# A change to a kernel

A Trainium2 kernel in raw Bass. Each change is traced through the code before it is run; then its result is given, and at the end why.

## The inputs

From the reference program:

~~~python
D_MODEL = 1024
BATCH = 1
SEQ = 1024
DEPTH = 1
N_ATT_HEADS = 8
ATT_HEAD_DIM = 128
KV_LORA = 256
IDX_HEADS = 8
IDX_DIM = 64
TOPK_MAX = 256
Q_BLOCK = 128
N_RET_HEADS = 4
RET_QK_DIM = 128
RET_V_DIM = 256
RET_CHUNK = 128
N_GROUPS = 4
EXPERTS_PER_GROUP = 4
N_EXPERTS = N_GROUPS * EXPERTS_PER_GROUP
EXPERT_FF = 256
TOP_K_EXPERTS = 2
EPS = 1e-6
ATT_Q_W = N_ATT_HEADS * ATT_HEAD_DIM
RET_QK_W = N_RET_HEADS * RET_QK_DIM
RET_V_W = N_RET_HEADS * RET_V_DIM
SPLITS = (ATT_Q_W, KV_LORA, IDX_HEADS * IDX_DIM, IDX_DIM, IDX_HEADS,
          RET_QK_W, RET_QK_W, RET_V_W, RET_V_W, D_MODEL, D_MODEL)
IN_WIDTH = sum(SPLITS)
kernel_name = "hybrid_dsa_retention_hmoe_block"
_drawn_inputs = setup_inputs
def setup_inputs(seed: int = 0) -> dict:
    key = jax.random.key(seed)
    ks = jax.random.split(key, 24)
    L = DEPTH
    f32 = jnp.float32
    def nrm(k, shape, fan_in):
        return jax.random.normal(k, shape, f32) * (fan_in ** -0.5)
    def gain(k, shape):
        return 1.0 + 0.02 * jax.random.normal(k, shape, f32)
    return {
        "x": jax.random.normal(ks[0], (BATCH, SEQ, D_MODEL), f32),
        "norm1_g": gain(ks[1], (L, D_MODEL)),
        "w_in": nrm(ks[2], (L, D_MODEL, IN_WIDTH), D_MODEL),
        "kv_norm_g": gain(ks[3], (L, KV_LORA)),
        "w_kv_up": nrm(ks[4], (L, KV_LORA, 2 * ATT_HEAD_DIM), KV_LORA),
        "q_norm_g": gain(ks[5], (L, ATT_HEAD_DIM)),
        "k_norm_g": gain(ks[6], (L, ATT_HEAD_DIM)),
        "idx_k_norm_g": gain(ks[7], (L, IDX_DIM)),
        "ret_norm_g": gain(ks[8], (L, N_RET_HEADS, RET_V_DIM)),
        "w_att_branch": nrm(ks[9], (L, ATT_Q_W, D_MODEL), ATT_Q_W),
        "w_ret_branch": nrm(ks[10], (L, RET_V_W, D_MODEL), RET_V_W),
        "w_out": nrm(ks[11], (L, D_MODEL, D_MODEL), D_MODEL),
        "norm2_g": gain(ks[12], (L, D_MODEL)),
        "w_group_router": nrm(ks[13], (L, D_MODEL, N_GROUPS), D_MODEL),
        "b_group_router": 0.01 * jax.random.normal(ks[14], (L, N_GROUPS), f32),
        "w_expert_router": nrm(ks[15], (L, D_MODEL, N_EXPERTS), D_MODEL),
        "b_expert_router": 0.01 * jax.random.normal(ks[16], (L, N_EXPERTS), f32),
        "w_exp_gate": nrm(ks[17], (L, N_EXPERTS, D_MODEL, EXPERT_FF), D_MODEL),
        "w_exp_up": nrm(ks[18], (L, N_EXPERTS, D_MODEL, EXPERT_FF), D_MODEL),
        "w_exp_down": nrm(ks[19], (L, N_EXPERTS, EXPERT_FF, D_MODEL), EXPERT_FF),
    }
def setup_inputs(seed=0):
    import zlib
    import numpy as np
    out = dict(_drawn_inputs(seed))
    spreads = {}
    factors = {'kv_norm_g': 4.135,
     'q_norm_g': 4.737,
     'k_norm_g': 7.95,
     'ret_norm_g': 21.436,
     'b_group_router': 15.638,
     'b_expert_router': 45.068,
     'norm2_g': 6.763}
    for name, (base, spread) in spreads.items():
        noise = np.random.default_rng([zlib.crc32(name.encode()), seed]).standard_normal(out[name].shape)
        drawn = base * np.exp(spread * noise) if base else spread * noise
        out[name] = __import__('jax').numpy.asarray(drawn.astype(out[name].dtype))
    for name, factor in factors.items():
        out[name] = (out[name] * factor).astype(out[name].dtype)
    return out
~~~

## The kernel

This version passes the check below. Parts that the changes do not touch are left out, as marked.

~~~python
from contextlib import ExitStack
import numpy as np
import concourse.bass as bass
from concourse import mybir
ALU = mybir.AluOpType
ACT = mybir.ActivationFunctionType
F32 = mybir.dt.float32
F32R = mybir.dt.float32r
I32 = mybir.dt.int32
U32 = mybir.dt.uint32
X = mybir.AxisListType.X
P = 128
S = 1024
D = 1024
NT = S // P
KT = D // P
HA, DH = 8, 128
# ... lines 18 to 20 left out
HR, DK, DV = 4, 128, 256
NG, EPG, NE, FF = 4, 4, 16, 256
# ... lines 23 to 25 left out
BANK = 512
# ... lines 27 to 82 left out
class Banks:
# ... lines 84 to 87 left out
        self.at = {}
    def use(self, name, bank, n=1):
        before = sorted({self.released[b] for b in range(bank, bank + n)} - {None})
        self.count[bank] += 1
        for b in range(bank, bank + n):
            self.released[b] = (bank, self.count[bank])
        self.at[name] = (bank, self.count[bank], before)
    def col(self, name):
        return self.at[name][0] * BANK
    def wait_free(self, eng, name):
        for b, n in self.at[name][2]:
            eng.wait_ge(self.free[b], n)
    def wait_full(self, eng, name):
        eng.wait_ge(self.full[self.at[name][0]], self.at[name][1])
    def wait_read(self, eng, name):
        eng.wait_ge(self.free[self.at[name][0]], self.at[name][1])
    def filled(self, inst, name):
        inst.then_inc(self.full[self.at[name][0]], 1)
    def read(self, inst, name):
        inst.then_inc(self.free[self.at[name][0]], 1)
# ... lines 108 to 120 left out
        self.n, self.half, self.parity = n, n // 2, n % 2
# ... lines 122 to 131 left out
def program(nc, w, scratch, out):
    ctx = ExitStack()
    with ctx:
        def sem(name):
            return ctx.enter_context(nc.semaphore(name))
# ... lines 137 to 148 left out
        small = sb("small", [P, 512])
# ... lines 150 to 157 left out
        n_hi = sb("n_hi", [P, KT, S], F32R)
        n_lo = sb("n_lo", [P, KT, S], F32R)
        NR, NH = 4, 4
# ... lines 161 to 163 left out
        w_hi = [sb(f"w_hi{i}", [P, BANK], F32R) for i in range(NH)]
        w_lo = [sb(f"w_lo{i}", [P, BANK], F32R) for i in range(NH)]
# ... lines 166 to 196 left out
        ro = r1t("ro", [P, NT, DV], 11008)
        gate = r1t("gate", [P, NT, 2 * DV], 13056)
        rT = r1t("rT", [P, S], 17408)
        rT_odd = [sb("rT_odd0", [P, BANK], at=up_at), r1t("rT_odd1", [P, BANK], 18432)]
# ... lines 201 to 214 left out
        c11_kept = r1t("c11_kept", [P, 4, BANK], 13312)
        prob = [r1t(f"prob{i}", [P, S], 4096 + i * S) for i in range(4)]
        pT = r1t("pT", [P, NT, 2, 4 * P], 8192)
# ... lines 218 to 266 left out
        q_dram, att_dram, ret_dram = scratch["q"], scratch["att"], scratch["ret"]
# ... lines 268 to 273 left out
        hi_ready, lo_ready, chunk_used = sem("hi_ready"), sem("lo_ready"), sem("chunk_used")
# ... lines 275 to 282 left out
        sT_done, state_done, ret_stored = sem("sT_done"), sem("state_done"), sem("ret_stored")
        o_mu, o_var, o_rstd, o_done = sem("o_mu"), sem("o_var"), sem("o_rstd"), sem("o_done")
# ... lines 285 to 307 left out
        def cols(src, c0, n, at=0):
# ... lines 309 to 359 left out
        ga, gb = number["ga"] * KT, number["gb"] * KT
        products = [("gb", 0), ("gb", 1)] + [(name, g) for name in REST for g in range(2)]
# ... lines 362 to 368 left out
        for c, (i, k) in enumerate(chunks):
# ... lines 370 to 372 left out
            elif k == KT - 1:
# ... lines 374 to 380 left out
        bk = Banks(full, free)
        def use_block(name):
            for b in range(8):
                bk.use((name, b), b)
        for k in range(KT):
            bk.use(("xT", 0, k), k)
        for b in range(4):
            bk.use(("kv", b), b)
        for k in range(KT):
            bk.use(("xT", 1, k), 4 + k % 4)
        for b in range(4, 8):
            bk.use(("kv", b), b)
        use_block("qi")
        for j in range(2):
            for half in range(2):
                bk.use(("cT", j, half), 2 * j + half)
        for half in range(2):
            bk.use(("kiT", half), 4 + half)
        for i in range(4):
            bk.use(("kvu", i), i)
        KT_TILE = 6
        for t in range(2, NT):
            if t == KT_TILE:
                for half in range(2):
                    bk.use(("kT", half), 6 + half)
            for h in range(HI):
                bk.use(("idx", t, h), 2 * ((h + (3 if t < KT_TILE else 0)) % 4), 2)
        def use_phase1(h):
            for half in range(2):
                bk.use(("krow", h, half), half)
            for half in range(2):
                bk.use(("sc", h, half), 2 + half)
            for i in range(4):
                bk.use(("kvs", h, i), 4 + i)
        def use_phase2(h):
            for i in range(4):
                bk.use(("ro", h, i), i)
# ... lines 418 to 424 stand in the diff
            if name == "ga":
                for g in range(2):
                    bk.use(("qT", 0, g), 2 + g)
            for f in range(4):
                bk.use((name, 4 + f), 4 + f)
# ... lines 430 to 436 stand in the diff
        STEPS = NT * HA
# ... lines 438 to 459 stand in the diff
        for t in range(NT):
            bk.use(("wo0", t), t)
        for t in range(4):
            bk.use(("wo1a", t), t)
        for t in range(NT):
            bk.use(("hT", t, 0), 4 + t % 4)
        for t in range(4, NT):
            bk.use(("wo1b", t), t)
        for t in range(4):
            bk.use(("hT", t, 1), t % 2)
        for g in range(2):
            bk.use(("rt", g), 2 + g)
        for t in range(4, NT):
            bk.use(("hT", t, 1), t % 2)
        bk.use(("lgt",), 4)
        bk.use(("rank",), 6)
        bk.use(("token",), 7)
        bk.use(("p_slot",), 6)
        B_XT, B_GU, B_AT, B_Y = 0, 2 * BANK, 3 * BANK, 4 * BANK
        def bank(name, n=BANK):
            c = bk.col(name)
            return ps[:, c:c + n]
        def used(c):
            if isinstance(used_at[c], int):
                return chunk_used, used_at[c]
# ... lines 485 to 492 left out
        block = ctx.enter_context(nc.Block())
        @block.sync
        def _(sp):
            def load_chunk(c):
                for slot_at, piece, _, before in raws[c]:
                    if before >= 0:
                        sp.wait_ge(lo_ready, before + 1)
# ... lines 500 to 507 left out
            for c in range(ga + 4):
# ... lines 509 to 513 left out
            def load_q(t):
                if t >= 2:
                    bk.wait_full(sp, ("qT", t - 2, 1))
# ... lines 517 to 519 left out
                bk.wait_full(sp, ("ro", HR - 2 + t, 3))
                rows = qrow[t][:].rearrange("p h d -> p (h d)")[:, 0:(1 + t) * BANK]
                sp.dma_start(rows, q_dram[t * P:(t + 1) * P, 0:(1 + t) * BANK]).then_inc(q_in[t], 16)
            sp.wait_ge(q0_stored, 16 * NT)
            load_q(0)
            for c in range(ga + 4, ga + KT):
# ... lines 526 to 528 left out
            for c in range(gb, gb + NR - 1):
                load_chunk(c)
            load_q(2)
            kept_rows = [n2_dram[i * 4 * P:(i + 1) * 4 * P, 0:BANK].rearrange("(f p) s -> p f s", p=P) for i in range(2)]
            for f in range(4):
                bk.wait_read(sp, ("ga", f))
            sp.dma_start(kept_rows[0], u1_kept[:]).then_inc(u1_out, 16)
            for f in range(4):
                bk.wait_read(sp, ("ga", 4 + f))
            sp.dma_start(kept_rows[1], c11_kept[:]).then_inc(c11_out, 16)
            for t in range(NT):
                if t + 3 < NT:
                    load_q(t + 3)
                if t == NT - 1:
                    bk.wait_read(sp, ("lg", HA * (NT - 1) - 1))
                    for c in range(gb + NR - 1, gb + NR + NH - 1):
                        load_chunk(c)
                for g in range(2):
                    bk.wait_read(sp, ("pv", t, g))
                sp.dma_start(att_dram.rearrange("(h p) s -> p h s", p=P)[:, :, t * P:(t + 1) * P],
# ... lines 549 to 551 left out
            load_chunk(gb + KT - 1)
# ... lines 553 to 556 left out
            for c in range(gb + KT, number["ba0"] * KT):
                load_chunk(c)
            sp.wait_ge(ret_stored, 48 * HR)
            for n, (name, k) in enumerate(act_chunks):
# ... lines 561 to 563 left out
                else:
                    sp.wait_ge(lo_ready, (number["m7"] + 1) * KT)
                src = att_dram if name[:2] == "ba" else ret_dram
# ... lines 567 to 578 left out
            def load_weights(b, j, e, **new):
                if j == 2:
                    rows = w["w_down"][bass.ds(e * FF, FF), :].rearrange("(p k) n -> p (k n)", p=P)
                    sp.dma_start(e_raw[b][2][:], rows, **new).then_inc(ew_in[b][2], 16)
                    return
                for at, src in ((0, w["w_gate"]), (FF, w["w_up"])):
                    rows = src[bass.ds(e * D, D), :].rearrange("(p k) f -> p (k f)", p=P)[:, j * 1024:(j + 1) * 1024]
                    sp.dma_start(e_raw[b][j][:, at * 4:at * 4 + 1024], rows, **new).then_inc(ew_in[b][j], 16)
# ... lines 587 to 626 left out
        @block.tensor
        def _(pe):
            mm, tr = nc.tensor.matmul, nc.tensor.transpose
            def three(out, a, b, first, last, skip=False):
                mm(out, a[0], b[0], start=first, stop=False, skip_group_check=skip)
                mm(out, a[0], b[1], start=False, stop=False, skip_group_check=skip)
                return mm(out, a[1], b[0], start=False, stop=last, skip_group_check=skip)
            def turn_q(t, g):
                pe.wait_ge(q_scaled, t + 1)
                bk.wait_free(pe, ("qT", t, g))
# ... lines 637 to 657 stand in the diff
                            bk.wait_free(pe, (name, b))
                        fs, ts = slice(f * P, (f + 1) * P), slice(q[1] * BANK, (q[1] + 1) * BANK)
                        at = 4 * q[0] + k % 4
                        last = three(bank((name, b)), (w_hi[c % NH][:, fs], w_lo[c % NH][:, fs]), (n_hi[:, at, ts], n_lo[:, at, ts]),
                                     starts and k % 4 == 0, k % 4 == 3, skip=True)
                        if k % 4 == 3:
                            bk.filled(last, (name, b))
                        elif f == 3:
                            last.then_inc(chunk_used, 1)
            def gemm(name):
# ... lines 668 to 673 left out
                for k in range(KT):
                    c = i * KT + k
                    pe.wait_ge(lo_ready, c + 1)
# ... lines 677 to 679 left out
                    wh, wl = w_hi[c % NH], w_lo[c % NH]
                    for b in range(8):
# ... lines 682 to 685 left out
                        if kind == "R":
                            t = slice(b * P, (b + 1) * P)
                            last = three(o[:, :width], (n_hi[:, k, t], n_lo[:, k, t]),
                                         (wh[:, :width], wl[:, :width]), f, l)
                        elif kind in ("C", "A") or b < 4:
                            fs = slice(b // 2 * P, (b // 2 + 1) * P)
                            ts = slice(b % 2 * BANK, (b % 2 + 1) * BANK)
                            act = (a_hi[n % 2][:, ts], a_lo[n % 2][:, ts]) if kind == "A" else (n_hi[:, k, ts], n_lo[:, k, ts])
                            last = three(o, (wh[:, fs], wl[:, fs]), act, f, l)
                        else:
                            for s in range(2):
                                t = slice((2 * (b - 4) + s) * P, (2 * (b - 4) + s + 1) * P)
                                last = three(o[:, s * DV:(s + 1) * DV], (n_hi[:, k, t], n_lo[:, k, t]),
                                             (wh[:, 2 * DK:], wl[:, 2 * DK:]), f and s == 0, l, skip=True)
                        if l:
                            bk.filled(last, (name, b))
                        elif b == 7:
                            last.then_inc(chunk_used, 1)
# ... lines 704 to 706 left out
            for t in range(4):
                pe.wait_ge(xn_done, t + 1)
                for k in range(KT):
                    last = turn_x(0, k, t)
                    if t == 3:
                        bk.filled(last, ("xT", 0, k))
            def turn_second(ks):
                pe.wait_ge(xn_done, NT)
                for k in ks:
# ... lines 716 to 718 left out
                    bk.filled(last, ("xT", 1, k))
            def kv_rows(k, tiles):
                c = number["kv"] * KT + k
                pe.wait_ge(lo_ready, c + 1)
                for b in tiles:
# ... lines 724 to 730 left out
                    elif b == 7:
                        last.then_inc(chunk_used, 1)
# ... lines 733 to 768 left out
            def turn_k():
                pe.wait_ge(k_n, NT)
                for half in range(2):
# ... lines 772 to 774 left out
                    bk.filled(last, ("kT", half))
# ... lines 776 to 778 left out
            for t in range(2, NT):
# ... lines 780 to 782 left out
                for h in range(HI):
# ... lines 784 to 786 left out
                    s = slice(h % 2 * DI, (h % 2 + 1) * DI)
                    for k0 in range(0, nk, BANK):
                        n = min(BANK, nk - k0)
                        qs, ks = slice(t * P, (t + 1) * P), slice(k0, k0 + n)
                        last = three(ps[:, c + k0:c + k0 + n], (qiT_hi[s, h // 2, qs], qiT_lo[h // 2][s, qs]),
                                     (kiT_hi[s, ks], kiT_lo[s, ks]), True, True)
                    bk.filled(last, name)
            def phase1(h):
                for half in range(2):
# ... lines 796 to 800 left out
                    for t in range(4):
                        cs = slice((4 * half + t) * P, (4 * half + t + 1) * P)
                        last = tr(bank(name)[:, t * P:(t + 1) * P], rkT[:, cs], ident)
                    bk.filled(last, name)
                for half in range(2):
                    name = ("sc", h, half)
                    bk.wait_free(pe, name)
                    for t in range(4):
                        cs = slice((4 * half + t) * P, (4 * half + t + 1) * P)
                        last = mm(bank(name)[:, t * P:(t + 1) * P], rkT[:, cs], rqT[h % 2][:, cs], start=True, stop=True)
                    bk.filled(last, name)
                for half in range(2):
                    pe.wait_ge(free[half], bk.at[("krow", h, half)][1])
                for i in range(4):
                    name = ("kvs", h, i)
                    bk.wait_free(pe, name)
                    for s in range(2):
                        c = 2 * i + s
                        if c < NT - 1:
                            last = mm(bank(name)[:, s * DV:(s + 1) * DV], krow[:, c, :], rv[h % 2][:, c, :], start=True, stop=True)
                    bk.filled(last, name)
            def phase2(h):
                pe.wait_ge(sT_done, h + 1)
                pe.wait_ge(state_done, h + 1)
                for i in range(4):
                    name = ("ro", h, i)
                    bk.wait_free(pe, name)
                    for s in range(2):
                        c = 2 * i + s
                        o = bank(name)[:, s * DV:(s + 1) * DV]
# ... lines 831 to 833 left out
                    bk.filled(last, name)
            def turn(h):
                pe.wait_ge(o_done, h + 1)
                for j in range(2):
                    for half in range(2):
                        name = ("rT", h, j, half)
                        bk.wait_free(pe, name)
                        for t in range(4):
                            last = tr(bank(name)[:, t * P:(t + 1) * P], ro[:, 4 * half + t, j * P:(j + 1) * P], ident)
# ... lines 843 to 849 stand in the diff
                    name = ("lg", m)
                    bk.wait_free(pe, name)
                    if h % 4 == 0:
                        bk.wait_read(pe, ("qT", t, h // 4))
                    c = bk.col(name)
                    for k0 in range(0, nk, BANK):
                        n = min(BANK, nk - k0)
                        last = three(ps[:, c + k0:c + k0 + n].rearrange("p (t k) -> p t k", k=P),
                                     (qT_hi[t % 2][:, h, :], (qT_lo[t % 2] if t else qT_lo_first)[h // 4][:, h % 4, :]),
                                     (kT_hi[:, k0:k0 + n].rearrange("p (t k) -> p t k", k=P), kT_lo[:, k0 // P:(k0 + n) // P]), True, True)
                    bk.filled(last, name)
                if LAG <= m < STEPS + LAG:
                    t, h = divmod(m - LAG, HA)
                    pe.wait_ge(p_done, m - LAG + 1)
                    for i in range(t // 4 + 1):
                        name = ("pT", m - LAG, i)
# ... lines 866 to 868 left out
                        bk.filled(last, name)
                if pv_at(m):
                    t, g, part = pv_at(m)
                    name = ("pv", t, g)
                    if part == 0:
                        bk.wait_free(pe, name)
                        for i in range(t // 4 + 1):
                            bk.wait_read(pe, ("pT", HA * t + 4 * g + 3, i))
                    for kt in range(part * (t + 1) // 4, (part + 1) * (t + 1) // 4):
                        last = mm(bank(name), kvu[:, kt, DH:2 * DH], pT[:, kt, g], start=kt == 0, stop=kt == t)
                    if part == 3:
                        bk.filled(last, name)
                if q_turned_at(m):
                    turn_q(*q_turned_at(m))
            for name in [b[0] for b in blocks[number["gb"]:number["wo0"]]]:
                gemm(name)
            def turn_h(t, c):
# ... lines 886 to 890 left out
                bk.filled(last, name)
            def logits(g, c):
# ... lines 893 to 900 left out
                if c == 1:
                    bk.filled(last, name)
# ... lines 903 to 910 left out
            def gemm_out(name, between):
                tiles = OUT_TILES[name]
                for k in range(KT):
                    n = number[name] * KT + k
                    pe.wait_ge(lo_ready, n + 1)
                    if name == "wo0":
                        pe.wait_ge(mix_lo, 2 * (k + 1))
                    for t in tiles:
# ... lines 919 to 924 left out
                        elif t == tiles[-1]:
                            last.then_inc(chunk_used, 1)
# ... lines 927 to 931 left out
            def last_rows():
                def step(t, k):
                    n = number["wo1b"] * KT + k
                    ts = slice(t * P, (t + 1) * P)
                    if t == 4:
                        pe.wait_ge(lo_ready, n + 1)
# ... lines 938 to 942 left out
                    elif t == NT - 1:
                        last.then_inc(chunk_used, 1)
# ... lines 945 to 1051 left out
        def _(act):
            seq = Seq(act, s_act)
            A = nc.scalar.activation
            def hi(c):
                if c >= len(chunks):
                    return
                width = width_of(c)
                if c in summed:
                    act.wait_ge(sums_done, summed.index(c) + 1)
                else:
                    act.wait_ge(w_in[raws[c][0][0]], landed[c])
                if c >= NH:
                    act.wait_ge(*used(c - NH))
                nc.scalar.copy(w_hi[c % NH][:, :width], split_from(c)[:, :width]).then_inc(hi_ready, 1)
# ... lines 1066 to 1151 left out
            def out_gate(p):
                if p:
                    act.wait_ge(o_done, 2 * p)
# ... lines 1155 to 1160 left out
            def out_head(h):
                if h == 2:
                    act.wait_ge(q0_stored, 16 * NT)
                for b in range(8):
# ... lines 1165 to 1168 left out
                    elif b < 4:
# ... lines 1170 to 1172 left out
                    bk.read(nc.scalar.copy(dst, bank(name)), name)
            def out_q(b):
                places = [qrow[t][:, 4:8].rearrange("p h d -> p (h d)") if b == 1 and t == 0 else (qst1 if b else qst0)[t][:]
                          for t in range(NT)]
                for t in range(NT):
                    name = (f"q{b}", t)
                    bk.wait_full(act, name)
                    bk.read(nc.scalar.copy(places[t], bank(name)), name)
# ... lines 1181 to 1183 left out
            def square_q0(t):
                for h in range(4):
                    col = S_QR + HA * t + h
# ... lines 1187 to 1193 left out
            def out_phase1(h):
                for half in range(2):
                    name = ("krow", h, half)
                    bk.wait_full(act, name)
                    bk.read(A(krow[:, 4 * half:4 * half + 4, :].rearrange("p t d -> p (t d)"), bank(name), ACT.Identity,
                              scale=cst[:, K_KD + h:K_KD + h + 1]), name)
                for half in range(2):
                    name = ("sc", h, half)
                    bk.wait_full(act, name)
                    bk.read(nc.scalar.copy(sT[:, 4 * half:4 * half + 4, :].rearrange("p t d -> p (t d)"), bank(name)), name)
                for i in range(4):
# ... lines 1205 to 1207 left out
                    bk.read(nc.scalar.copy(state[:, 2 * i:2 * i + m, :].rearrange("p t d -> p (t d)"), bank(name, m * DV)), name)
            def out_phase2(h):
                if h:
                    act.wait_ge(full[7], bk.at[("rT", h - 1, 1, 1)][1])
                for i in range(4):
                    name = ("ro", h, i)
                    bk.wait_full(act, name)
                    for s in range(2):
                        c = 2 * i + s
                        inst = A(ro[:, c, :], bank(name)[:, s * DV:(s + 1) * DV], ACT.Identity,
                                 scale=cst[:, K_QD + h:K_QD + h + 1], accum_out=small[:, 96 + c:97 + c])
                        bk.read(inst, name) if s else seq(inst)
            def out_stats(h):
                act.wait_ge(o_mu, h + 1)
                for c in range(NT):
                    inst = A(junk2[:], ro[:, c, :], ACT.Square, bias=small[:, 104 + c:105 + c], accum_out=small[:, 112 + c:113 + c])
                    seq(inst) if c < NT - 1 else inst.then_inc(o_var, 1)
                act.wait_ge(o_var, h + 1)
            def out_turn(h):
                for j in range(2):
                    dst = [r[:] for r in rT_odd] if j else [rT[:, 0:BANK], rT[:, BANK:]]
                    if h:
                        act.wait_ge(ret_stored, 48 * h)
                    for half in range(2):
                        name = ("rT", h, j, half)
                        bk.wait_full(act, name)
                        bk.read(A(dst[half], bank(name), ACT.Identity,
                                  scale=gains[:, GRT + 2 * h + j:GRT + 2 * h + j + 1]), name)
                    for half in range(2):
                        bk.wait_read(act, ("rT", h, j, half))
                    rows = ret_dram[(2 * h + j) * P:(2 * h + j + 1) * P, :]
                    if j:
                        for half in range(2):
                            act.dma_start(rows[:, half * BANK:(half + 1) * BANK], dst[half]).then_inc(ret_stored, 16)
                    else:
                        act.dma_start(rows, rT[:]).then_inc(ret_stored, 16)
            def out_block(name):
                for k in range(KT):
                    hi(number[name] * KT + k + NH - 1)
                    if name == "gate1":
                        square_q0(k)
                kind, i = name[:-1], int(name[-1])
                {"gate": out_gate, "head": out_head, "q": out_q}[kind](i)
                if name == "q1":
                    hi(ga + NH - 1)
            def out_qT(t, g):
                name = ("qT", t, g)
# ... lines 1255 to 1258 left out
                nc.scalar.copy(qT_hi[t % 2][:, 4 * g:4 * g + 4, :].rearrange("p h q -> p (h q)"), bank(name)).then_inc(qT_hi_done, 1)
            def out_first(name):
                hi(ga + NH)
                out_stats(3)
                for c in range(ga + NH + 1, ga + KT):
                    hi(c)
# ... lines 1265 to 1272 stand in the diff
                    out_stats(1)
# ... lines 1274 to 1279 stand in the diff
                    bk.wait_read(act, ("lg", m))
                    A(prob[h % 4][:, :nk], prob[h % 4][:, :nk], ACT.Exp, bias=small[:, 128 + h:129 + h],
                      scale=-1.0, accum_out=small[:, 144 + h:145 + h]).then_inc(ex_done, 1)
                if pv_at(m) and pv_at(m)[2] == 3:
# ... lines 1284 to 1289 stand in the diff
                        act.wait_ge(att_stored[t % 2], 16 * (t // 2))
                    bk.read(nc.scalar.copy(aT[t % 2][:, 4 * g:4 * g + 4, :].rearrange("p h q -> p (h q)"), bank(name)), name)
                if q_turned_at(m - 1):
                    out_qT(*q_turned_at(m - 1))
                if LAG - 1 <= m < STEPS + LAG - 1:
                    t, h = divmod(m - LAG + 1, HA)
                    g = h // 4
                    for i in range(t // 4 + 1):
                        name = ("pT", m - LAG + 1, i)
                        bk.wait_full(act, name)
                        n = min(4, t + 1 - 4 * i)
                        if m == LAG - 1:
# ... lines 1302 to 1304 left out
                        bk.read(nc.scalar.copy(pT[:, 4 * i:4 * i + n, g, h % 4 * P:(h % 4 + 1) * P],
# ... lines 1306 to 1316 left out
            def turned_sum(n, k):
                q, at = ((0, 1), (0, 0), (1, 0), (0, 1))[n], f_sum[(1, 0, 0, 1)[n]]
                act.wait_ge(t_built, 4 * (0, 0, 1, 2)[n] + k + 1)
                if n:
                    act.wait_ge(*used(gb + (3, 7, 15)[n - 1]))
                nc.scalar.copy(n_hi[:, 4 * q[0] + k, q[1] * BANK:(q[1] + 1) * BANK], at[:, k]).then_inc(t_hi, 1)
            def out_product(j):
                name, g = products[j]
                for f in range(4):
                    nb = (name, 4 * g + f)
                    if j == 0:
                        bk.wait_full(act, ("gb", f))
                        bk.read(nc.scalar.copy(sig[3][:, f, 0:BANK], bank(("gb", f))), ("gb", f))
                    if j == 1:
                        bk.wait_full(act, ("gb", 4 + f))
                        bk.read(A(sig[2][:, f, 0:BANK], bank(("gb", 4 + f)), ACT.Sigmoid), ("gb", 4 + f))
# ... lines 1333 to 1342 left out
            for c in range(6 * KT):
                if c >= 4 and c % 4 == 0:
                    out_product(c // 4 - 1)
                hi(gb + c + NH - 1)
                for n, first in enumerate((4, 8, 18, 25)):
                    if first <= c < first + 4:
                        turned_sum(n, c - first)
# ... lines 1350 to 1352 left out
            def mix_part(m):
                act.wait_ge(mixed, m + 1)
                f, hs = m // 2, slice(m % 2 * BANK, (m % 2 + 1) * BANK)
                nc.scalar.copy(n_hi[:, f, hs], sig[2 + f // 4][:, f % 4, hs]).then_inc(mix_hi, 1)
# ... lines 1357 to 1484 left out
        def _(dve):
# ... lines 1486 to 1522 left out
            for b in range(8):
                dve.wait_ge(qi_hi_done, b + 1)
                hs = slice(b % 2 * BANK, (b % 2 + 1) * BANK)
                bk.read(V.tensor_tensor(qiT_lo[b // 2][:, hs], bank(("qi", b)), qiT_hi[:, b // 2, hs].bitcast(F32), ALU.subtract), ("qi", b))
            for half in range(2):
                dve.wait_ge(ki_hi_done, half + 1)
                hs = slice(half * BANK, (half + 1) * BANK)
                bk.read(V.scalar_tensor_tensor(kiT_lo[:, hs], bank(("kiT", half)), gains[:, GKI:GKI + 1], kiT_hi[:, hs].bitcast(F32),
                                               ALU.mult, ALU.subtract), ("kiT", half))
            def lo_kT():
                for half in range(2):
                    name = ("kT", half)
                    dve.wait_ge(kT_hi_done, half + 1)
                    bk.read(V.scalar_tensor_tensor(kT_lo[:, 4 * half:4 * half + 4], bank(name).rearrange("p (t k) -> p t k", k=P), gains[:, GK:GK + 1],
# ... lines 1537 to 1558 left out
            def out_phase1(h):
                for half in range(2):
                    bk.wait_read(dve, ("sc", h, half))
                V.tensor_tensor(sT[:], sT[:], cst[:, K_RM + h * P:K_RM + (h + 1) * P].unsqueeze(1).to_broadcast([P, NT, P]),
                                ALU.mult).then_inc(sT_done, 1)
                for i in range(4):
                    bk.wait_read(dve, ("kvs", h, i))
                for c in range(1, NT - 1):
                    inst = V.scalar_tensor_tensor(state[:, c, :], state[:, c - 1, :], GC[h], state[:, c, :], ALU.mult, ALU.add)
                    if c == NT - 2:
# ... lines 1569 to 1580 stand in the diff
                    src = qrow[t][:, 4:8] if t == 0 else qst1[t][:].rearrange("p (h d) -> p h d", d=DH)
                    if t:
                        dve.wait_ge(q_squares, t)
                    seq(V.tensor_tensor(q_sq[:], src, src, ALU.mult))
                    V.tensor_reduce(small[:, S_QR + HA * t + 4:S_QR + HA * (t + 1)], q_sq[:], X, ALU.add).then_inc(q_squares, 1)
            def take_rounds(sc, first, end):
                for r in range(first, end):
# ... lines 1588 to 1590 left out
            for t in range(NT):
                nk = (t + 1) * P
                sc = dist[:, tile_off(t):tile_off(t) + nk]
                if nk <= TOPK:
# ... lines 1595 to 1597 left out
                    continue
# ... lines 1599 to 1603 left out
            def out_qT(t, g):
                if (t, g) == (0, 0):
                    dve.wait_ge(q1_stored, 16 * (NT - 1))
                if (t, g) == (1, 1):
                    dve.wait_ge(ret_stored, 48 * HR)
                dve.wait_ge(qT_hi_done, 2 * t + g + 1)
                name = ("qT", t, g)
                bk.read(V.tensor_tensor((qT_lo[t % 2] if t else qT_lo_first)[g][:].rearrange("p h q -> p (h q)"), bank(name),
                                        qT_hi[t % 2][:, 4 * g:4 * g + 4, :].rearrange("p h q -> p (h q)").bitcast(F32), ALU.subtract), name)
# ... lines 1613 to 1626 stand in the diff
                    name = ("lg", m)
                    bk.wait_full(dve, name)
                    c = bk.col(name)
                    if m >= 4:
                        for i in range((m - 4) // HA // 4 + 1):
                            bk.wait_full(dve, ("pT", m - 4, i))
                    bk.read(V.tensor_tensor_reduce(out=prob[h % 4][:, :nk], in0=ps[:, c:c + nk], in1=dist[:, tile_off(t):tile_off(t) + nk],
                                                   scale=-(2.0 ** -(h + 1)), scalar=3e38, op0=ALU.add, op1=ALU.min,
                                                   accum_out=small[:, 128 + h:129 + h]), name)
                if m >= 1:
                    t, h = divmod(m - 1, HA)
                    nk = (t + 1) * P
                    dve.wait_ge(ex_done, m)
# ... lines 1640 to 1645 stand in the diff
                if n >= len(act_chunks):
                    return
                dve.wait_ge(a_hi_ready, n + 1)
                V.tensor_tensor(a_lo[n % 2][:], a_raw[n % 2][:], a_hi[n % 2][:].bitcast(F32), ALU.subtract).then_inc(a_lo_ready, 1)
            def sub(out, a, b):
                return V.tensor_tensor(out, a, b, ALU.subtract)
# ... lines 1652 to 1673 left out
            def n_part(r, q, k):
                return [n[:, 4 * r + k, q * BANK:(q + 1) * BANK].bitcast(F32) for n in (n_hi, n_lo)]
# ... lines 1676 to 1692 left out
            def turned_lo_sum(n, k):
# ... lines 1694 to 1696 left out
                sub(n_lo[:, 4 * q[0] + k, q[1] * BANK:(q[1] + 1) * BANK], at[:, k], hi_part).then_inc(t_lo, 1)
                dve.wait_ge(t_lo, 4 * n + k + 1)
            def out_product(j):
                name, g = products[j]
                for f in range(4):
# ... lines 1702 to 1704 left out
                    if out is None:
                        continue
# ... lines 1707 to 1709 left out
                    elif name == "m6":
                        bk.wait_read(dve, ("gb", f))
# ... lines 1712 to 1874 left out
            for j, part in enumerate((p_hi, p_lo)):
                inst = V.tensor_tensor(tile_p[:, :, j, :], tile_hot, part[:].bitcast(F32).unsqueeze(2).to_broadcast([P, NS, 32]), ALU.mult)
# ... lines 1877 to 1931 left out
        def _(pool):
# ... lines 1933 to 1936 left out
            def rstd(dst, src, n, width, last=None):
                seq(G.tensor_scalar(dst, src, 1.0 / width, EPS, ALU.mult, ALU.add))
                inst = G.tensor_tensor(dst, dst, nhalf.to_broadcast([P, n]), ALU.pow)
# ... lines 1940 to 1943 left out
            def lo(c):
# ... lines 1945 to 1948 left out
                G.tensor_tensor(w_lo[c % NH][:, :width], split_from(c)[:, :width], w_hi[c % NH][:, :width].bitcast(F32),
                                ALU.subtract).then_inc(lo_ready, 1)
# ... lines 1951 to 1969 left out
            def scale_q(t0, n):
                qr = small[:, S_QR + HA * t0:S_QR + HA * (t0 + n)]
                rstd(qr, qr, n * HA, DH)
                qr = qr.rearrange("p (t h) -> p t h", h=HA)
                pool.wait_ge(rest_in, 16)
                seq(G.tensor_tensor(qr, qr, cst[:, K_SI:K_SI + HA].unsqueeze(1).to_broadcast([P, n, HA]), ALU.mult))
            def scale_rows(t):
                pool.wait_ge(q_in[t % 2], 16 * (t // 2 + 1))
                G.tensor_tensor(qrow[t % 2][:], qrow[t % 2][:], small[:, S_QR + HA * t:S_QR + HA * (t + 1)].unsqueeze(2).to_broadcast([P, HA, DH]),
                                ALU.mult).then_inc(q_scaled, 1)
# ... lines 1980 to 1984 left out
            def run_states(h, cs):
                for i in range(4):
                    bk.wait_read(pool, ("kvs", h, i))
                for c in cs:
                    seq(G.tensor_scalar(stmp[:], state[:, c - 1, :], GC[h], 0.0, ALU.mult, ALU.add))
                    inst = G.tensor_tensor(state[:, c, :], state[:, c, :], stmp[:], ALU.add)
# ... lines 1991 to 1995 left out
            def means(h):
                for i in range(4):
                    bk.wait_read(pool, ("ro", h, i))
                G.tensor_scalar(small[:, 104:112], small[:, 96:104], -1.0 / DV, 0.0, ALU.mult, ALU.add).then_inc(o_mu, 1)
            def scales(h):
                pool.wait_ge(o_var, h + 1)
                rstd(small[:, 120:128], small[:, 112:120], NT, DV, (o_rstd, 1))
                pool.wait_ge(o_rstd, h + 1)
            def norm_rows(cs):
                for c in cs:
                    inst = G.tensor_scalar(ro[:, c, :], ro[:, c, :], small[:, 104 + c:105 + c], small[:, 120 + c:121 + c], ALU.add, ALU.mult)
                seq(inst)
            def gate_rows(h):
                G.tensor_tensor(ro[:], ro[:], gate[:, :, h % 2 * DV:(h % 2 + 1) * DV], ALU.mult).then_inc(o_done, 1)
            norm_in, states_in = {"q0": 0, "gate1": 1, "q1": 2}, {"head1": 0, "q0": 1, "head3": 2, "q1": 3}
            def out_block(name):
                for k in range(KT):
                    lo(number[name] * KT + k + NH - 1)
                    if name in norm_in:
# ... lines 2015 to 2019 left out
                        if k == 2:
                            gate_rows(norm_in[name])
# ... lines 2022 to 2028 left out
                if name == "q1":
                    lo(ga + NH - 1)
            def out_first(name):
                pool.wait_ge(q0_squares, NT)
                pool.wait_ge(q_squares, 1)
                scale_q(0, 1)
                scale_rows(0)
                means(3)
                pool.wait_ge(q_squares, 2)
                scale_q(1, 1)
                lo(ga + NH)
# ... lines 2040 to 2048 stand in the diff
                if what == "first":
                    out_first(m)
                if what == "phase2" and m < 3:
                    means(m)
            for t in range(2, NT):
                scale_rows(t)
            pool.wait_ge(p_done, STEPS)
            for c in range(gb, gb + NH - 1):
                lo(c)
            def rstd2(g):
                gs = slice(4 * g, 4 * g + 4)
# ... lines 2060 to 2063 left out
            for b in blocks[number["gb"]:number["wo1b"]]:
                ahead(b[0])
            for k in range(KT):
                lo(number["wo1b"] * KT + k + NH - 1)
# ... lines 2068 to 2104 left out
def kernel(**inputs):
# ... lines 2106 to 2130 left out
    scratch = {n: nc.dram_tensor(f"{n}_dram", (S, D), F32, kind=SCRATCH).ap() for n in ("q", "att", "ret", "n2")}
# ... lines 2132 to 2135 left out
~~~

## The check

Each version is built for the chip and then run in the instruction-level simulator with its race detector on. The run must end, and the outputs must be finite and agree with the reference within bounds. A version can fail by a data race, a semaphore race, a deadlock, NaN or inf, wrong values, a read of memory that it has not written, or a refusal by the build. The simulator fills memory that was never written with NaN and refuses most reads of bytes that still belong to an earlier tile.

## Change 1, to the kernel above

~~~diff
--- before.py
+++ after.py
@@ -418,7 +418,7 @@
         def use_turn(h):
             for j in range(2):
                 for half in range(2):
-                    bk.use(("rT", h, j, half), (0 if h == HR - 1 else 4) + 2 * j + half)
+                    bk.use(("rT", h, j, half), 4 + 2 * j + half)
         def use_first(name):
             for f in range(4):
                 bk.use((name, f), 4 + f)
@@ -430,7 +430,7 @@
         ret_order = [("block", "gate0"), ("block", "head0"), ("phase1", 0), ("block", "head1"), ("phase2", 0),
                      ("phase1", 1), ("block", "q0"), ("turn", 0), ("phase2", 1), ("block", "gate1"), ("turn", 1),
                      ("block", "head2"), ("phase1", 2), ("block", "head3"), ("phase2", 2), ("phase1", 3),
-                     ("block", "q1"), ("turn", 2), ("phase2", 3), ("first", "ga"), ("turn", 3)]
+                     ("block", "q1"), ("turn", 2), ("phase2", 3), ("first", "ga")]
         for what, n in ret_order:
             {"block": use_block, "phase1": use_phase1, "phase2": use_phase2, "turn": use_turn, "first": use_first}[what](n)
         SQ_ACT = range(NT - 1)
@@ -438,22 +438,28 @@
         LAG = 3
         def q_turned_at(m):
             t, h = divmod(m, HA)
-            at = (3, 5) if t == 0 else (1, 4)
+            if m in (6, 8):
+                return 1, (m - 6) // 2
+            if t == 0:
+                return None
+            at = (2, 4) if t == 1 else (1, 4)
             return (t + 1, at.index(h)) if h in at and t + 1 < NT else None
         def pv_at(m):
             if LAG + 4 <= m < STEPS + LAG + 4:
                 (t, h) = divmod(m - LAG - 4, HA)
                 return t, h // 4, h % 4
         for m in range(STEPS + LAG + 4):
+            if m == HA:
+                use_turn(HR - 1)
             if m < STEPS:
-                bk.use(("lg", m), 2 * (m % 2), 2)
+                bk.use(("lg", m), 2 * (m % 2), 1 if m < 3 * HA else 2)
             if LAG <= m < STEPS + LAG:
                 for i in range((m - LAG) // HA // 4 + 1):
-                    bk.use(("pT", m - LAG, i), 4 + i)
+                    bk.use(("pT", m - LAG, i), 1 if m < 2 * HA else 4 + i)
             if pv_at(m) and pv_at(m)[2] == 0:
-                bk.use(("pv", *pv_at(m)[:2]), 6)
+                bk.use(("pv", *pv_at(m)[:2]), 3 if m < 2 * HA else 6)
             if q_turned_at(m):
-                bk.use(("qT", *q_turned_at(m)), 7)
+                bk.use(("qT", *q_turned_at(m)), 3 if m < HA else 7)
         use_first("gb")
         for name in [b[0] for b in blocks[number["m6"]:number["wo0"]]]:
             use_block(name)
@@ -637,21 +643,33 @@
                 for s in range(4):
                     last = tr(bank(("qT", t, g))[:, s * P:(s + 1) * P], qrow[t % 2][:, 4 * g + s, :], ident)
                 bk.filled(last, ("qT", t, g))
+            def gate_pair(m):
+                for n in (2 * m, 2 * m + 1):
+                    k, f = 4 + n // 4, n % 4
+                    c = ga + k
+                    if f == 0:
+                        pe.wait_ge(lo_ready, c + 1)
+                    if k == 4:
+                        bk.wait_free(pe, ("ga", 4 + f))
+                    fs = slice(f * P, (f + 1) * P)
+                    last = three(bank(("ga", 4 + f)), (w_hi[c % NH][:, fs], w_lo[c % NH][:, fs]), (n_hi[:, k, 0:BANK], n_lo[:, k, 0:BANK]),
+                                 False, k == 7, skip=True)
+                    if k == 7:
+                        bk.filled(last, ("ga", 4 + f))
+                    elif f == 3:
+                        last.then_inc(chunk_used, 1)
             def product(name):
                 i = number[name]
                 starts = name in ("m6", "m5")
                 q = {"m6": (0, 1), "m7": (0, 0), "m4": (1, 0), "m5": (0, 1), "m3": (1, 1)}.get(name)
                 turns = {"m6": 0, "m7": 4, "m4": 8, "m5": 12}
-                for k in range(KT):
+                for k in range(4 if name == "ga" else KT):
                     c = i * KT + k
                     pe.wait_ge(lo_ready, c + 1)
                     if name in turns and k < 4:
                         pe.wait_ge(t_lo, turns[name] + k + 1)
                     if name in FIRST:
                         q, starts = (k // 4, 0), k < 4
-                    if name == "ga" and k == 4:
-                        for g in range(2):
-                            turn_q(0, g)
                     for f in range(4):
                         b = 4 * (k // 4) + f
                         if k % 4 == 0:
@@ -843,7 +861,13 @@
                         bk.filled(last, name)
             for what, n in ret_order:
                 {"block": gemm, "phase1": phase1, "phase2": phase2, "turn": turn, "first": product}[what](n)
+            for g in range(2):
+                turn_q(0, g)
             for m in range(STEPS + LAG + 4):
+                if m < HA:
+                    gate_pair(m)
+                if m == HA:
+                    turn(HR - 1)
                 if m < STEPS:
                     t, h = divmod(m, HA)
                     nk = (t + 1) * P
@@ -1265,8 +1289,6 @@
                 out_qT(0, 0)
                 out_qT(0, 1)
                 A(small[:, 497:498], small[:, 500:501], ACT.Exp)
-                for c in range(gb, gb + NH - 1):
-                    hi(c)
             for what, m in ret_order:
                 {"block": out_block, "phase1": out_phase1, "phase2": out_phase2, "turn": out_turn, "first": out_first}[what](m)
                 if what == "phase2" and m == 1:
@@ -1274,6 +1296,10 @@
                 if what == "phase1" and m in (1, 3):
                     out_stats(m - 1)
             for m in range(STEPS + LAG + 4):
+                if m == HA + 1:
+                    out_turn(HR - 1)
+                    for c in range(gb, gb + NH - 1):
+                        hi(c)
                 if m < STEPS:
                     t, h = divmod(m, HA)
                     nk = (t + 1) * P
@@ -1284,6 +1310,8 @@
                     t, g, _ = pv_at(m)
                     name = ("pv", t, g)
                     bk.wait_full(act, name)
+                    if t == 0 and g == 0:
+                        act.wait_ge(o_done, HR)
                     if t == 1 and g == 0:
                         act.wait_ge(ret_stored, 48 * HR)
                     if t >= 2 and g == 0:
@@ -1569,12 +1597,16 @@
                         inst.then_inc(state_done, 1)
                     else:
                         seq(inst)
+            def norm_row(c):
+                return V.tensor_scalar(ro[:, c, :], ro[:, c, :], small[:, 104 + c:105 + c], small[:, 120 + c:121 + c], ALU.add, ALU.mult)
+            def gate_rows(h):
+                V.tensor_tensor(ro[:], ro[:], gate[:, :, h % 2 * DV:(h % 2 + 1) * DV], ALU.mult).then_inc(o_done, 1)
             def out_phase2(h):
                 dve.wait_ge(o_rstd, h + 1)
                 for c in range(NT):
-                    inst = V.tensor_scalar(ro[:, c, :], ro[:, c, :], small[:, 104 + c:105 + c], small[:, 120 + c:121 + c], ALU.add, ALU.mult)
+                    inst = norm_row(c)
                 seq(inst)
-                V.tensor_tensor(ro[:], ro[:], gate[:, :, h % 2 * DV:(h % 2 + 1) * DV], ALU.mult).then_inc(o_done, 1)
+                gate_rows(h)
             def out_q1():
                 for t in range(NT):
                     bk.wait_read(dve, ("q1", t))
@@ -1613,14 +1645,16 @@
             for f in range(4):
                 bk.wait_full(dve, ("ga", f))
                 bk.read(V.tensor_copy(u1_kept[:, f], bank(("ga", f))), ("ga", f))
-            out_phase2(3)
             out_qT(0, 0)
             out_qT(0, 1)
-            dve.wait_ge(o_done, HR)
-            for f in range(4):
-                bk.wait_full(dve, ("ga", 4 + f))
-                bk.read(V.tensor_copy(c11_kept[:, f], bank(("ga", 4 + f))), ("ga", 4 + f))
+            dve.wait_ge(o_rstd, HR)
             for m in range(STEPS + 1):
+                if m == HA:
+                    gate_rows(HR - 1)
+                    dve.wait_ge(o_done, HR)
+                    for f in range(4):
+                        bk.wait_full(dve, ("ga", 4 + f))
+                        bk.read(V.tensor_copy(c11_kept[:, f], bank(("ga", 4 + f))), ("ga", 4 + f))
                 if m < STEPS:
                     t, h = divmod(m, HA)
                     nk = (t + 1) * P
@@ -1640,6 +1674,10 @@
                     seq(V.reciprocal(small[:, 152 + h % 2:153 + h % 2], small[:, 144 + h:145 + h]))
                     V.tensor_scalar(prob[h % 4][:, :nk], prob[h % 4][:, :nk], small[:, 152 + h % 2:153 + h % 2], None, ALU.mult).then_inc(p_done, 1)
                     dve.wait_ge(p_done, m)
+                if m < HA - 1:
+                    norm_row(m)
+                elif m == HA - 1:
+                    seq(norm_row(m))
                 if q_turned_at(m - 1):
                     out_qT(*q_turned_at(m - 1))
             def a_part(n):
@@ -2040,9 +2078,9 @@
                 scales(3)
                 for c in range(ga + NH + 1, ga + KT):
                     lo(c)
+                scale_rows(1)
                 pool.wait_ge(q_squares, NT)
                 scale_q(2, NT - 2)
-                scale_rows(1)
             for what, m in ret_order:
                 if what == "block":
                     out_block(m)
~~~

### Trace

1. The diff, hunk by hunk.
   - `use_turn`: all heads now use PSUM banks 4 to 7; head 3 used 0 to 3.
   - `ret_order` loses `("turn", 3)`.
   - `q_turned_at`, bank uses: q tile 1 turns at m = 6 and 8, tile 2 at m = 10 and 12; `use_turn(3)` at m = 8; `lg` one bank before m = 24; `pT` bank 1 and `pv` bank 3 before m = 16; `qT` bank 3 before m = 8, else bank 7.
   - PE: new `gate_pair`; `product("ga")` stops at k = 4; `turn_q(0, g)` after `ret_order`; `turn(3)` at m = 8.
   - ACT: `hi(gb..)` and `out_turn(3)` move to the head of m = 9; new wait on `o_done` at pv(0,0).
   - DVE: `norm_row(m)` spread over m = 0..7, then `gate_rows(3)` and the `c11_kept` copies at m = 8.
   - Pool: `scale_rows(1)` before the wait on `q_squares`.

2. Does `gate_pair` cover chunks ga+4..ga+7 exactly? n = 2m, 2m+1; k = 4 + n//4. m=0: k=4, f=0,1; m=1: k=4, f=2,3; m=4: k=6, f=0,1; m=7: k=7, f=2,3. The operand `n_hi[:, k, 0:BANK]` equals the old `at = 4*q[0] + k % 4` with q = (1, 0). `chunk_used` rises at f=3 for k=4,5,6 and the fills come at k=7, as `product` did. It closes.

3. Does `start=False` at k=4 add onto the right data? `use_first` puts `("ga", f)` and `("ga", 4+f)` both in bank 4+f, and old `product` also had `starts = k < 4`, so the second group continues the first sum. The Trainium skill's page on PSUM says a matmul without `first_mm` accumulates where the written bit is set, and that a `first_mm` matmul in that bank and quadrant clears it. Between the two groups only banks 0 to 3 are written: qT(0) in 2 and 3, lg in 0 and 2, pT in 1, qT(1,0) in 3. Banks 4 to 7 keep their sum. It closes.

4. Are the one-bank `lg` regions large enough? For m < 24, t ≤ 2 and nk ≤ 384, below 512 columns. At m=24 `lg` takes banks 0 and 1, and `before` holds the last users of both; at m=25 the same for 2 and 3. It closes.

5. Do `gate` and `ro` stay alive longer without being overwritten? `ro` spans 11008..13055, `gate` 13056..17151. `pT` starts at 8192 with 1024 per kt, so kt=0,1 end at 10239, below `ro`. kt=2 is first written for t=2, at ACT m=18, after `out_turn(3)` in program order. `c11_kept` at 13312 overlaps `gate`, but its copies follow `dve.wait_ge(o_done, HR)`. The place of `aT` is left out; the added wait on `o_done` guards it. Nothing fails in the printed lines.

6. Does `norm_row` read finished statistics? `dve.wait_ge(o_rstd, HR)` precedes the loop; Pool's `scales(3)` raises `o_rstd` after `means(3)`. `seq(norm_row(7))` precedes `gate_rows(3)` at m=8. It closes.

7. Is Pool's earlier `scale_rows(1)` fed? `scale_q(1, 1)` runs earlier in `out_first`, and `pool.wait_ge(q_in[t % 2], 16 * (t // 2 + 1))` guards the row load. The lines with `load_q(1)` are left out. Nothing printed makes this load depend on the later Pool work.

8. Is the path up to m=8 free of a cycle? DVE m=7 reads lg 7, normalises step 6, runs `norm_row(7)` and does `out_qT(1, 0)`, which needs ACT's `qT_hi_done` 3. ACT does that at m=7 after exp 7 and before its pT wait. PE m=7 issues lg 7 and pT(4), then pv(0,0) part 0 waits for bank 3, freed by DVE's `out_qT(1, 0)`. DVE m=8 then runs `gate_rows(3)`, and ga 4+f is full from PE m=7. PE m=8 runs `turn(3)` once `o_done` is 4 and DVE has read banks 4 to 7. All of this moves, apart from any wait in left-out lines.

9. What does the rest of PE m=8 wait on? lg 8 needs lg 6 read and qT(1,0) read: met. pT(5) needs `p_done` 6 and pT(4) read: met by DVE m=6 and ACT m=6. pv part 1 follows. Last is `turn_q(*q_turned_at(8))`, that is `(1, 1)`. Its bank is `3 if m < HA else 7`; 8 is not below 8, so bank 7. In the bank table at m=8, `use_turn(HR - 1)` ran first and gave bank 4 + 2 + 1 = 7 to `("rT", 3, 1, 1)`. So `bk.wait_free(pe, ("qT", t, g))` waits for `free[7]` to reach the count of rT(3,1,1).

10. Who raises that count? Only `out_turn(3)`: `bk.read(A(dst[half], bank(name), ...), name)` with j=1, half=1. On ACT it stands under `if m == HA + 1`, at the head of m=9. Can ACT reach m=9 while PE is held at the end of m=8?

11. ACT m=8: exp 8 waits for lg 8 read by DVE, which happens. `pv_at(8)` is part 1, so nothing. `q_turned_at(7)` is None. Then `if LAG - 1 <= m`: `name = ("pT", m - LAG + 1, i)` = pT(6), and `bk.wait_full(act, name)`.

12. When does PE fill pT(6)? `name = ("pT", m - LAG, i)` gives m - 3 = 6, so m=9. Cross-check of the offset on the first trip: ACT m=2 waits for pT(0), which PE fills at m=3. So ACT at step m always needs PE at step m+1.

13. The cycle is therefore closed: PE at the end of m=8 waits for ACT's read of bank 7 at m=9; ACT at m=8 waits for PE's pT(6) at m=9. Could another increment satisfy either wait? `before` names the latest user of bank 7, and ACT alone reads rT. `full[1]` reaches the count of pT(6) only with its own fill. Neither engine's instruction stream can step past its wait.

14. Remaining places. DVE's `out_qT(1, 1)` also waits on `ret_stored` 192, which hangs on the same `out_turn(3)`. SP after the `c11_kept` store waits in `load_q(3)` for qT(1,1) full, and is stuck behind the same point. Moving `hi(gb..)` to m=9 is sound alone, since it needs `chunk_used` from `gate_pair`.

15. Weighing: no data race or wrong bank is shown before m=8, and the banks and values otherwise agree. The PE and ACT cycle at bank 7 and pT(6) is certain on every schedule, because both waits lie in fixed per-engine order. The forecast is a deadlock, with PE held in `turn_q(1, 1)` and ACT held on pT(6).

Verdict before the run: it deadlocks (chance of passing: 3 in 100).

### Result

The version deadlocked.

~~~text
DeadlockException: Deadlock detected!
simulate(): machine quiescent with 25 timeline(s) still parked — deadlock:
  core 0 I-12096: parked on SemWait { wait: SyncWait { sync_type: semaphore, id: 112, ant_name: Some("bank_full1"), wait_mode: sem_ge_imm, wait_value: Some(28), wait_reg: None }, receive_overhead_ns: 8 }
  core 0 I-15016: parked on SemWait { wait: SyncWait { sync_type: semaphore, id: 113, ant_name: Some("bank_full2"), wait_mode: sem_ge_imm, wait_value: Some(39), wait_reg: None }, receive_overhead_ns: 11 }
  core 0 I-17180: parked on SemWait { wait: SyncWait { sync_type: semaphore, id: 171, ant_name: Some("q_in1"), wait_mode: sem_ge_imm, wait_value: Some(32), wait_reg: None }, receive_overhead_ns: 35 }
  core 0 I-507: parked on SemWait { wait: SyncWait { sync_type: semaphore, id: 118, ant_name: Some("bank_full7"), wait_mode: sem_ge_imm, wait_value: Some(25), wait_reg: None }, receive_overhead_ns: 0 }
  core 0 I-6158: parked on SemWait { wait: SyncWait { sync_type: semaphore, id: 126, ant_name: Some("bank_free7"), wait_mode: sem_ge_imm, wait_value: Some(24), wait_reg: None }, receive_overhead_ns: 29 }
[cut]
~~~

## Trying a fix

Step 13 found this cycle: `bank_free7` at 24 is PE in `turn_q(1, 1)`, and `bank_full1` at 28 is ACT before pT(6). A repair must read rT(3,1,1) before that ACT wait; `out_turn(HR - 1)` at the head of m = 8 does so and keeps every bank assignment.

~~~diff
--- before.py
+++ after.py
@@ -1297,5 +1297,5 @@
                     out_stats(m - 1)
             for m in range(STEPS + LAG + 4):
-                if m == HA + 1:
+                if m == HA:
                     out_turn(HR - 1)
                     for c in range(gb, gb + NH - 1):
~~~

ACT reaches m = 8 once PE fills pT(5), which follows `turn(3)` in PE's m = 8. That turn needs only DVE's `gate_rows(3)` and `c11_kept` copies, so no new cycle appears. ACT then frees bank 7 for `turn_q(1, 1)`. The moved `hi` calls need `chunk_used` from k = 4 to 6, already raised by m = 5. The remaining risk is an overlap in left-out placements, where the spread rows keep `ro` and `gate` alive longer; a pass is more likely. Chance of passing: 73 in 100.

The patched version passed the check.

The run confirms that the cycle is gone, with no fault behind it in the simulator; the patched version was not run on a chip. The patch cures the fault, but puts `out_turn(HR - 1)` and the `hi` calls ahead of ACT's m = 8 work. "A repair must read rT(3,1,1) before that ACT wait" is too strong: the printed lines also allow the second q turn one step later, `m in (6, 9)`, since PE then fills pT(6) before it waits for bank 7; this was not run.

## Why change 1 failed

The rule comes from the code: each queue meets its waits in program order, so a wait whose release stands behind another wait on the releasing queue can close a cycle. Before the change, head 3's turn used banks 0 to 3 and `out_turn(3)` ran in `ret_order`, so ACT had read it before the loop began.

A chip would hang too; the Trainium skill's page on hangs names unsatisfiable semaphore waits as a cause.

The trace in hindsight. The forecast of a deadlock was right, and steps 9 to 13 decided it. Step 7's doubt about `load_q(1)` is settled: Pool is parked on `q_in1` at 32, the wait of `scale_rows(3)`, so `scale_rows(1)` had passed its wait at 16. Step 8's reservation is settled too, since the tensor queue reached the end of m = 8. Step 14's `ret_stored` wait stands in the code, but the vector queue parked earlier, on lg 9. Step 5 rested on left-out lines for the place of `aT`; the failure did not settle that, and the pass of the patched version showed no fault there.

To carry over. When work moves into a software-pipelined loop and its PSUM bank is shared with a later use, compare the iteration at which each queue waits for the bank with the iteration at which the other queue frees it, counting the lag between the queues.
